# A change to a kernel

A Trainium2 kernel in raw Bass. Each change is traced through the code before it is run; then its result is given, and at the end why.

## The inputs

From the reference program:

~~~python
D_MODEL = 1024
BATCH = 1
SEQ = 512
DEPTH = 1
N_META = 16
D_SSD = D_MODEL
D_CONF = D_MODEL
D_MIX = D_SSD + D_CONF
SSD_HEADDIM = 64
SSD_HEADS = D_SSD // SSD_HEADDIM
SSD_GROUPS = 4
SSD_HPG = SSD_HEADS // SSD_GROUPS
SSD_STATE = 128
SSD_CONV = 4
SSD_CHUNK = 128
D_XBC = D_SSD + 2 * SSD_GROUPS * SSD_STATE
CONF_KERNEL = 31
D_IN = D_SSD + D_XBC + SSD_HEADS + 2 * D_CONF
PEER_HEADS = 8
PEER_NKEYS = 128
PEER_EXPERTS = PEER_NKEYS * PEER_NKEYS
PEER_DKEY = 256
PEER_TOPK = 16
PEER_BLOCK = 256
EPS = 1e-5
HEAD_DIM = 64
N_Q_HEADS = 8
N_KV_HEADS = 2
Q_REP = N_Q_HEADS // N_KV_HEADS
ATTN_WIDTH = N_Q_HEADS * HEAD_DIM
KV_WIDTH = N_KV_HEADS * HEAD_DIM
WINDOW = 128
ATTN_BLOCK = 128
N_GMLP_GROUPS = 8
GMLP_WIDTH = D_MODEL - ATTN_WIDTH
GMLP_GROUP_DIM = GMLP_WIDTH // N_GMLP_GROUPS
CHUNK = 128
MIX_WIDTH = ATTN_WIDTH + GMLP_WIDTH
IN_WIDTH = ATTN_WIDTH + 2 * KV_WIDTH + 2 * GMLP_WIDTH
N_EXPERTS = 32
TOP_K = 4
D_FF = D_MODEL
SWIGLU_LIMIT = 7.0
SWIGLU_ALPHA = 1.702
def setup_inputs(seed=0):
    out = dict(first_inputs(seed))
    for name, value in second_inputs(seed + 1).items():
        if name != "x":
            out[name + "_2"] = value
    return out
def setup_inputs(seed=0):
    import zlib
    import numpy as np
    out = dict(_drawn_inputs(seed))
    spreads = {}
    factors = {'ssd_conv_b': 2.778,
     'ssd_D': 10.657,
     'conf_conv_b': 3.146,
     'conf_ln_g': 2.779,
     'conf_ln_b': 5.152,
     'b_in_2': 3.62,
     'sinks_2': 49.815,
     'ln_v_g_2': 6.527,
     'ln_v_b_2': 24.121,
     'b_spatial_2': 4.153,
     'b_router_2': 4.347,
     'b_gate_2': 8.0,
     'b_up_2': 8.0,
     'b_down_2': 6.364,
     'ln2_b_2': 2.852,
     'ssd_norm_w': 2.751,
     'norm_ffn_w': 2.884,
     'b_out_2': 2.699}
    for name, (base, spread) in spreads.items():
        noise = np.random.default_rng([zlib.crc32(name.encode()), seed]).standard_normal(out[name].shape)
        drawn = base * np.exp(spread * noise) if base else spread * noise
        out[name] = __import__('jax').numpy.asarray(drawn.astype(out[name].dtype))
    for name, factor in factors.items():
        out[name] = (out[name] * factor).astype(out[name].dtype)
    return out
~~~

## The kernel

This version passes the check below. Parts that the changes do not touch are left out, as marked.

~~~python
from contextlib import ExitStack
import concourse.bass as bass
from concourse import mybir
F32 = mybir.dt.float32
F32R = mybir.dt.float32r
I32 = mybir.dt.int32
U32 = mybir.dt.uint32
BF16 = mybir.dt.bfloat16
ACT = mybir.ActivationFunctionType
ALU = mybir.AluOpType
AX = mybir.AxisListType
P = 128
D = 1024
KD = D // P
T = 512
M = T // P
META = 16
TA = T + META
HALF = TA // 2
EPS = 1e-5
D_XBC = 2048
HEADS = 16
GROUPS = 4
# ... lines 24 to 32 left out
def chained(eng, sem, start=0):
    n = [start]
    def step(ins):
        n[0] += 1
        ins.then_inc(sem, 1)
        eng.wait_ge(sem, n[0])
# ... lines 39 to 54 left out
    def sem(self, name):
        self.sems.append(self.nc.alloc_semaphore(f"{self.name}_{name}"))
        return self.sems[-1]
# ... lines 58 to 68 left out
            def _(pool):
                pool.memset(c.ident[:], 0.0).then_inc(made, 1)
                pool.memset(c.ones[:], 1.0).then_inc(made, 1)
                pool.wait_ge(made, 2)
                pool.affine_select(out=c.ident[:], in_=c.ident[:], compare_op=ALU.not_equal, fill=1.0, base=0,
                                   pattern=[[-1, P]], channel_multiplier=1).then_inc(made, 1)
                pool.affine_select(out=c.upper[:], in_=c.ones[:], compare_op=ALU.is_ge, fill=0.0, base=0,
                                   pattern=[[1, P]], channel_multiplier=-1).then_inc(made, 1)
                pool.iota(c.count_i[:], pattern=[[1, P]], base=0, channel_multiplier=0).then_inc(made, 1)
                pool.wait_ge(made, 5)
                pool.tensor_copy(c.count[:], c.count_i[:]).then_inc(made, 1)
                pool.wait_ge(made, 6)
# ... lines 81 to 83 left out
def stage_norm_in(nc, c, a):
    with Stage(nc, "norm") as s:
# ... lines 86 to 97 left out
        def part(i):
            m = (M, *range(M))[i // 2]
            n, at = (P, META + m * P) if m < M else (META, 0)
            return n, slice(4 * (i % 2), 4 * (i % 2) + 4), slice(at, at + n)
        with s.block() as block:
            @block.sync
            def _(sp):
                sp.dma_start(x[0:META, M, :], a["meta_tokens"]).then_inc(loaded[M], 16)
                for m in range(M):
                    sp.dma_start(x[:, m, :], tokens(a["x"][0])[:, m, :]).then_inc(loaded[m], 16)
                    if m == 0:
                        sp.dma_start(wn[:], a["norm_mix_w"]).then_inc(wn_in, 16)
                for i, at in enumerate(FIRST_COLUMNS):
                    sp.dma_start(first_weights(c, i), rows(a["w_in"][0])[:, :, at:at + P]).then_inc(c.w_in[i], 16)
            @block.scalar
            def _(act):
# ... lines 114 to 119 left out
                def scale(j, m):
# ... lines 121 to 164 left out
            def _(pe):
                i = 0
                for j, m in enumerate((M, *range(M))):
                    n = P if m < M else META
                    pe.wait_ge(scaled, 1 + j)
                    for h in range(2):
                        if i >= 4:
                            pe.wait_ge(copied, i - 3)
                        for k in range(4):
                            t = pe.transpose(tp[:, i % 4, k, 0:n], x[0:n, m, (4 * h + k) * P:(4 * h + k + 1) * P],
                                             c.ident[0:n, 0:n])
                        t.then_inc(turned, 1)
                        i += 1
def stage_project(nc, c, a):
# ... lines 179 to 194 left out
    with Stage(nc, "proj") as s:
# ... lines 196 to 222 left out
        consts_in = s.sem("consts_in")
# ... lines 224 to 240 left out
        with s.block() as block:
            @block.sync
            def _(sp):
                def load(n):
                    sp.dma_start(w[n % RING], w_in[:, :, column(n):column(n) + P]).then_inc(w_in_sem[n % RING], 16)
                assert tuple(column(n) for n in range(RING)) == FIRST_COLUMNS
                sp.dma_start(wdt[:], w_in[:, :, COL_DT:COL_DT + HEADS]).then_inc(consts_in, 16)
                sp.dma_start(dtb[:], a["ssd_dt_bias"].to_broadcast([P, HEADS])).then_inc(consts_in, 16)
                sp.dma_start(taps[:], a["conf_taps"]).then_inc(consts_in, 16)
                sp.dma_start(cbias[:], a["conf_conv_b"]).then_inc(consts_in, 16)
                sp.dma_start(xtaps[:], a["ssd_taps"]).then_inc(consts_in, 16)
                sp.dma_start(xbias[:], a["ssd_conv_b"]).then_inc(consts_in, 16)
                sp.dma_start(diag, a["conf_diag"][:, CUT:CK, :]).then_inc(diag_in, 16)
                for n in range(RING, JOBS):
                    sp.wait_ge(low, n - RING + 1)
                    load(n)
            @block.gpsimd
            def _(pool):
                for b in range(4):
                    pool.memset(raw[:, b, 0:CONV - 1], 0.0).then_inc(zeroed, 1)
                pool.wait_ge(dt_high, 1)
                pool.tensor_tensor(wdt_lo[:], wdt[:], wdt_hi[:].bitcast(F32), ALU.subtract).then_inc(dt_low, 1)
            @block.tensor
            def _(pe):
# ... lines 265 to 274 left out
                def turn_dt():
                    flat = dtT[:].rearrange("e h n -> e (h n)")
                    pe.wait_ge(*released(DT_TURN - 3))
                    for m in range(M + 1):
                        n, at = (META, 0) if m == 0 else (P, META + (m - 1) * P)
# ... lines 280 to 313 left out
            def _(act):
# ... lines 315 to 317 left out
                def silu(x):
                    act.wait_ge(conv_out, x + 1)
                    act.activation(c.xbcT[:, x, :], acc[:, x % 4, :], ACT.Silu).then_inc(silu_out, 1)
                def first_tap(i):
# ... lines 322 to 324 left out
                    act.activation(c.yT[:, KD + i, :], gated[:, i % 2, 0:T], ACT.Identity, scale=taps[:, i, 0:1],
                                   bias=cbias[:, i:i + 1])
                    act.activation(odd[:], gated[:, i % 2, 1:1 + T], ACT.Copy, scale=taps[:, i, 1:2]).then_inc(conv_tap, 1)
                for n in range(RING):
                    split(n)
                act.wait_ge(consts_in, 96)
                act.activation(wdt_hi[:], wdt[:], ACT.Copy).then_inc(dt_high, 1)
                act.wait_ge(zeroed, 6)
                for n in range(JOBS):
                    if n == DT_JOB:
                        act.wait_ge(dt_done, 1)
                        act.activation(dtT[:], ps[0:HEADS, 6:8, 0:HALF], ACT.Copy).then_inc(dt_out, 1)
                    if n == DT_TURN + 1:
                        act.wait_ge(dt_raw, 2)
                        act.activation(e2[:], e1[:], ACT.Exp, scale=-1.0).then_inc(dt_e, 1)
                        act.wait_ge(dt_e, 1)
                        act.activation(e3[:], e2[:], ACT.Ln, bias=1.0).then_inc(dt_l, 1)
# ... lines 342 to 351 left out
                    elif kind == "x":
# ... lines 353 to 356 left out
                        act.activation(acc[:, i % 4, :], raw[:, i % 4, 0:TA], ACT.Identity, scale=xtaps[:, i, 0:1],
                                       bias=xbias[:, i:i + 1]).then_inc(raw_tap, 1)
                    elif kind == "z":
                        act.activation(c.zT[:, i, :], ps[:, 2 * (n % 4), :], ACT.Silu).then_inc(z_out, 1)
# ... lines 361 to 372 left out
            def _(dve):
# ... lines 374 to 378 left out
                def dt_start():
                    dve.wait_ge(dt_turned, 1)
                    dtp = ps[:, 7, 0:16 * (M + 1)].rearrange("p (m h) -> p m h", m=M + 1)
                    bias = dtb[:].unsqueeze(1).to_broadcast([P, M, HEADS])
# ... lines 383 to 400 left out
                def low_part(n):
                    dve.wait_ge(high, n + 1)
                    dve.tensor_tensor(w_lo[:, n % RING, :, :], w[n % RING], w_hi[:, n % RING, :, :].bitcast(F32),
                                      ALU.subtract).then_inc(low, 1)
# ... lines 405 to 421 left out
                def long_conv(i, part):
# ... lines 423 to 425 left out
                    y = c.yT[:, KD + i, :]
# ... lines 427 to 438 left out
                def add_tail():
                    y = c.yT[:, KD + LAST, :]
# ... lines 441 to 450 left out
                dve.wait_ge(consts_in, 96)
# ... lines 452 to 468 left out
def stage_ssd(nc, c, a):
    CH = M + 1
    with Stage(nc, "ssd") as s:
        alog = s.sb("alog", [P, HEADS])
        dsk = s.sb("dsk", [P, KD])
        nw = s.sb("nw", [P, KD])
        acs = s.sb("acs", [P, CH, HEADS])
        keep = s.sb("keep", [P, CH, HEADS])
        dec = s.sb("dec", [P, CH, HEADS])
        xdt = [s.sb(f"xdt{i}", [P, HEADS, 64]) for i in range(2)]
        xw = s.sb("xw", [P, HEADS, 64])
        btok = s.sb("btok", [P, GROUPS, P])
        state = [s.sb(f"state{i}", [P, HEADS, 64]) for i in range(2)]
# ... lines 482 to 486 left out
        gam = s.sb("gam", [P, KD])
        bet = s.sb("bet", [P, KD])
        csq = s.sb("csq", [P, KD, T])
        crstd = s.sb("crstd", [P, M])
        X = s.ps("X", [P, 2, 512])
        R = s.ps("R", [P, 2, 4, P])
        CB = s.ps("CB", [P, 4, P])
        Y = s.ps("Y", [P, 2, 512])
        tot = s.ps("tot", [P, 512])
        alog_in, consts_in = s.sem("alog_in"), s.sem("consts_in")
        aneg, dta_ok, cs_done, cs_ok, w_exp, chain, dve_w = (
# ... lines 498 to 505 stand in the diff
            s.sem(n) for n in ("c_sum", "c_centred", "c_squared", "c_added", "c_sq_sum", "c_var", "c_root", "c_inv", "c_spread",
                               "c_normed", "c_done"))
        c_sums, y_sums = CB[:, 2, 0:M], CB[:, 3, 0:M * GROUPS]
        cs = CB[:, 0:2, 0:CH * HEADS]
        wide = [X[:, 0, :], X[:, 1, :], *(R[:, i, :, :].rearrange("p r t -> p (r t)") for i in range(2))]
        def cols(ch):
            return (0, META) if ch == 0 else (META + (ch - 1) * P, P)
        with s.block() as block:
            @block.sync
            def _(sp):
                sp.dma_start(alog[:], a["ssd_A_log"].to_broadcast([P, HEADS])).then_inc(alog_in, 16)
                sp.dma_start(dsk[:], a["ssd_D"]).then_inc(consts_in, 16)
                sp.dma_start(nw[:], a["ssd_norm_w"]).then_inc(consts_in, 16)
                sp.dma_start(gam[:], a["conf_ln_g"]).then_inc(consts_in, 16)
# ... lines 520 to 545 stand in the diff
                    for i in range(first, end):
# ... lines 547 to 557 stand in the diff
                        pe.wait_ge(s_ok, ch)
                    for h in range(2):
                        for k in range(4):
                            t = pe.transpose(X[0:n, h, k * P:(k + 1) * P], c.xbcT[:, 4 * h + k, at:at + n], c.ident[:])
                        t.then_inc(x_turned, 1)
                def new_state(ch):
                    n = cols(ch)[1]
                    pe.wait_ge(xw_ok, ch + 1)
                    pe.wait_ge(b_taken, ch + 1)
                    for g in range(GROUPS):
                        mm = pe.matmul(X[:, g // 2, (g % 2) * 256:(g % 2) * 256 + 256], btok[0:n, g, :],
                                       xw[0:n, 4 * g:4 * g + 4, :].rearrange("p h d -> p (h d)"), start=True, stop=True)
# ... lines 570 to 581 stand in the diff
                        pe.wait_ge(dve_w, n)
                    pe.matmul(CB[:, n % 2, :], c.xbcT[:, XT + g, at:at + P], c.xbcT[:, XT + 4 + g, at:at + P],
                              start=True, stop=True).then_inc(r_done, 1)
                def square_sums(n):
                    pe.wait_ge(squared, n + 1)
                    for k in range(2):
                        mm = pe.matmul(y_sums[:, n:n + 1], sq[:, n % 4, k, :], c.ones[:, 0:1], start=(k == 0), stop=(k == 1))
                    mm.then_inc(sums, 1)
                def turn_b(ch):
                    at, n = cols(ch)
                    pe.wait_ge(xdt_ok, ch + 1)
                    for g in range(GROUPS):
                        t = pe.transpose(X[0:n, 0, g * P:(g + 1) * P], c.xbcT[:, XT + g, at:at + n], c.ident[:])
                    t.then_inc(b_turned, 1)
                def conf_square_sums(m):
                    pe.wait_ge(c_added, KD - 1)
                    pe.matmul(c_sums[:, m:m + 1], csq[:, 0, m * P:m * P + P], c.ones[:, 0:1],
                              start=True, stop=True).then_inc(c_sq_sum, 1)
                def conf_spread():
                    pe.wait_ge(c_inv, 1)
                    for m in range(M):
                        mm = pe.matmul(tot[:, m * P:m * P + P], crstd[:, m:m + 1].to_broadcast([P, P]), c.ident[:],
# ... lines 604 to 620 stand in the diff
                    if n >= 2:
                        pe.wait_ge(y_taken, n - 1)
                    for r in range(4):
                        h = 4 * g + r
                        out = Y[64 * (r % 2):64 * (r % 2) + 64, n % 2, (r // 2) * P:(r // 2) * P + P]
# ... lines 626 to 631 stand in the diff
                        if g == 2:
                            turn(ch + 1)
                        if g == 3 and ch + 1 < M:
# ... lines 635 to 647 stand in the diff
                pe.wait_ge(inv, 1)
                pe.wait_ge(e_exp, 16)
                for g in range(GROUPS):
                    for m in range(M):
                        n = GROUPS * m + g
                        mm = pe.matmul(wide[g][:, m * P:m * P + P], rstd[:, n:n + 1].to_broadcast([P, P]), c.ident[:],
                                       start=True, stop=True)
                    mm.then_inc(spread, 1)
            @block.scalar
# ... lines 657 to 668 stand in the diff
                    ch, g = n // 4 + 1, n % 4
                    at = (ch - 1) * P
                    act.wait_ge(y_taken, n + 1)
                    if n >= 4:
                        act.wait_ge(sums, n - 3)
                    act.activation(sq[:, n % 4, :, :], c.yT[:, 2 * g:2 * g + 2, at:at + P], ACT.Square).then_inc(squared, 1)
# ... lines 675 to 683 stand in the diff
                    ch, g = n // 4 + 1, n % 4
                    for r in range(4):
                        h = 4 * g + r
                        ins = act.activation(lmat[:, n % 2, r, :], R[:, n % 2, r, :], ACT.Relu, scale=-1.0, bias=acs[:, ch, h:h + 1])
# ... lines 688 to 724 stand in the diff
                        dve.wait_ge(x_turned, 2 * ch + h + 1)
                        ins = dve.tensor_tensor(xdt[ch % 2][0:n, 8 * h:8 * h + 8, :],
                                                X[0:n, h, :].rearrange("p (h d) -> p h d", h=8),
                                                c.dt[0:n, ch, 8 * h:8 * h + 8].unsqueeze(2).to_broadcast([n, 8, 64]), ALU.mult)
# ... lines 729 to 745 stand in the diff
                    dve.wait_ge(r_done, n + 1)
                    if n >= 2:
                        dve.wait_ge(y_done, n - 1)
                    dve.tensor_tensor(cbm[:, n % 2, :], CB[:, n % 2, :], c.upper[:], ALU.mult).then_inc(dve_w, 1)
                    dve.wait_ge(q_exp, n + 1)
                    dve.tensor_tensor(cw[:, n % 2, :, :], cw[:, n % 2, :, :],
                                      c.xbcT[:, XT + 4 + g, at:at + P].unsqueeze(1).to_broadcast([P, 4, P]), ALU.mult)
                    dve.wait_ge(e_exp, n + 1)
                    dve.wait_ge(dve_w, n + 1)
                    dve.tensor_tensor(lmat[:, n % 2, :, :], lmat[:, n % 2, :, :],
                                      cbm[:, n % 2, :].unsqueeze(1).to_broadcast([P, 4, P]), ALU.mult).then_inc(w_ok, 1)
                def conf_centre(i):
                    y = c.yT[:, KD + i, :]
                    dve.wait_ge(c_sum, 1)
                    dve.scalar_tensor_tensor(out=y, in0=tot[:], scalar=-1.0 / D, in1=y,
                                             op0=ALU.mult, op1=ALU.add).then_inc(c_centred, 1)
                def conf_scale(i):
# ... lines 763 to 794 stand in the diff
                        ins = dve.scalar_tensor_tensor(out=c.yT[:, j, at - META:at - META + P],
                                                       in0=c.xbcT[:, j, at:at + P], scalar=dsk[:, j:j + 1],
                                                       in1=Y[:, n % 2, k * P:k * P + P], op0=ALU.mult, op1=ALU.add)
                    step(ins)
                    y = c.yT[:, 2 * g:2 * g + 2, at - META:at - META + P]
# ... lines 800 to 807 stand in the diff
                dve.reciprocal(rstd[:], rstd[:]).then_inc(inv, 1)
                for j in range(KD):
                    dve.wait_ge(spread, j // 2 + 1)
                    dve.scalar_tensor_tensor(out=c.yT[:, j, :], in0=c.yT[:, j, :], scalar=nw[:, j:j + 1],
# ... lines 812 to 815 left out
def stage_out_proj(nc, c, a):
    KT, RAW, RING = 2 * KD, 8, 6
    w_dram = rows(a["w_out"][0])
    with Stage(nc, "out1") as s:
# ... lines 820 to 832 left out
        with s.block() as block:
            @block.sync
            def _(sp):
                def load(k):
                    sp.dma_start(raw(k), w_dram[:, k, :]).then_inc(loaded[(k - OUT_AHEAD) % RAW], 16)
                for k in range(OUT_AHEAD, OUT_AHEAD + RAW):
                    load(k)
                sp.dma_start(c.h[:], tokens(a["x"][0])).then_inc(res_in, 16)
                for k in range(OUT_AHEAD + RAW, KT):
                    sp.wait_ge(w_low, k - RAW + 1)
                    load(k)
                for i in range(TILES_AHEAD):
                    sp.dma_start(quarter(c, i), a["peer_w_query"][i]).then_inc(c.tile_in[i], 16)
                sp.dma_start(quarter(c, TILES_AHEAD), a["norm_ffn_row"].to_broadcast([P, D])).then_inc(c.ffn_in, 16)
            @block.scalar
            def _(act):
                for k in range(KT):
                    if k == RING:
                        act.activation(c.rms[:, M:M + 1], c.ones[:, 0:1], ACT.Sqrt)
                    if k >= RING:
                        act.wait_ge(used, k - RING + 1)
                    act.activation(y_hi[:, k % RING, :], c.yT[:, k, :], ACT.Copy).then_inc(y_high, 1)
# ... lines 855 to 859 left out
                for m in range(M - 1):
                    v = c.rms[:, m:m + 1]
# ... lines 862 to 864 left out
                    act.activation(v, v, ACT.Sqrt).then_inc(rooted, 1)
# ... lines 866 to 900 left out
            def _(dve):
                for k in range(KT):
                    r = k % RING
                    dve.wait_ge(y_high, k + 1)
                    dve.tensor_tensor(y_lo[:, r, :], c.yT[:, k, :], y_hi[:, r, :].bitcast(F32),
                                      ALU.subtract).then_inc(y_low, 1)
                    dve.wait_ge(w_high, k + 1)
                    dve.tensor_tensor(w_lo[:, r, :], raw(k), w_hi[:, r, :].bitcast(F32),
                                      ALU.subtract).then_inc(w_low, 1)
# ... lines 910 to 914 left out
                def root(m):
                    v = c.rms[:, m:m + 1]
                    dve.wait_ge(squared, m + 1)
                    dve.tensor_scalar(v, v, 1.0 / D, EPS, ALU.mult, ALU.add).then_inc(meaned, 1)
# ... lines 919 to 924 left out
def stage_token_norm(nc, c, a, name, dst, dstT=None, centre=False, norm=True, row_w=None, row_b=None, col_w=None,
                     save=None, first=None):
    src = c.h
    with Stage(nc, name) as s:
# ... lines 929 to 940 left out
        with s.block() as block:
            @block.sync
            def _(sp):
                if row_w is not None:
                    sp.dma_start(rw[:], row_w.to_broadcast([P, D])).then_inc(w_in, 16)
                if row_b is not None:
                    sp.dma_start(rb[:], row_b.to_broadcast([P, D])).then_inc(w_in, 16)
                if col_w is not None:
                    sp.dma_start(cwt[:], col_w).then_inc(w_in, 16)
                if first is not None:
                    sp.dma_start(fw[:], first[1].to_broadcast([P, D])).then_inc(first_in, 16)
                if save is not None:
                    for m in range(M):
                        sp.wait_ge(scaled, m + 1)
                        sp.dma_start(tokens(save)[:, m, :], dst[:, m, :]).then_inc(saved, 16)
                    sp.wait_ge(saved, 16 * M)
            @block.scalar
            def _(act):
# ... lines 959 to 971 left out
                act.activation(stat[:, 1, :], stat[:, 1, :], ACT.Sqrt).then_inc(root, 1)
            @block.vector
            def _(dve):
                step = chained(dve, chain)
                if norm:
                    if centre:
                        dve.wait_ge(summed, M)
                        step(dve.tensor_scalar(stat[:, 0, :], stat[:, 0, :], 1.0 / D, None, ALU.mult))
                        for m in range(M):
                            dve.tensor_scalar(dst[:, m, :], src[:, m, :], stat[:, 0, m:m + 1], None,
                                              ALU.subtract).then_inc(centred, 1)
                    dve.wait_ge(squared, M)
                    dve.tensor_scalar(stat[:, 1, :], stat[:, 1, :], 1.0 / D, EPS, ALU.mult, ALU.add).then_inc(var, 1)
# ... lines 985 to 1016 left out
            def _(pe):
                if dstT is None:
                    return
                for i in range(2 * M):
                    m, h = i // 2, i % 2
                    if h == 0 and norm:
                        pe.wait_ge(scaled, m + 1)
                    if i >= 4:
                        pe.wait_ge(copied, i - 3)
                    for k in range(4):
                        t = pe.transpose(tp[:, i % 4, k, :], dst[:, m, (4 * h + k) * P:(4 * h + k + 1) * P], c.ident[:])
                    t.then_inc(turned, 1)
NQ = 2 * PH
G = 4
TD = T - P
# ... lines 1032 to 1037 left out
def stage_retrieve(nc, c, a):
    QT, R, H_BANKS = 4, 4, 4
# ... lines 1040 to 1051 left out
    with Stage(nc, "score") as s:
# ... lines 1053 to 1060 left out
        S = s.sb("S", [P, 2, 4, QT, NK])
# ... lines 1062 to 1096 left out
        with s.block() as block:
# ... lines 1098 to 1120 left out
            def _(pool):
                pool.wait_ge(x_low, 2 * M)
                pool.wait_ge(w_l, 1)
                for i in range(1, TILES):
                    pool.wait_ge(w_h, i + 1)
                    pool.tensor_tensor(w_lo[:, i % R, :], w[:, i % R, :], w_hi[:, i % R, :].bitcast(F32),
                                       ALU.subtract).then_inc(w_l, 1)
            @block.tensor
            def _(pe):
# ... lines 1130 to 1162 left out
                def product(i):
                    kind, n = order[i]
                    at = 0 if kind == "q" else P
# ... lines 1166 to 1253 left out
            def _(dve):
                step = chained(dve, chain)
                def scale(m):
# ... lines 1257 to 1349 left out
TB = 64
BATCHES = TD // TB
def stage_gate_matrix(nc, c, a):
    U = 4
    R = 4
# ... lines 1355 to 1359 left out
    with Stage(nc, "gates") as s:
# ... lines 1361 to 1394 left out
        with s.block() as block:
            @block.vector
            def _(dve):
# ... lines 1398 to 1402 left out
                with dve.Fori(0, BATCHES) as b:
                    for g in range(per * R):
                        u = g % R
                        at = dve.snap(b * TB + g * U)
# ... lines 1407 to 1423 left out
            def _(pool):
                pool.wait_ge(wd_h, 1)
                pool.tensor_tensor(wd_lo[:, 0, :], wd[:, 0, :], wd_hi[:, 0, :].bitcast(F32), ALU.subtract).then_inc(first_l, 1)
# ... lines 1427 to 1462 left out
            def _(act):
# ... lines 1464 to 1476 left out
                def distance(n):
                    if n >= 2:
                        act.wait_ge(tented, n - 1)
                    act.activation(far[:, n % 2, :], c.count[:], ACT.Abs, scale=-1.0,
                                   bias=c.idxT[:, 0, n * U + (U - 1):n * U + U]).then_inc(spread, 1)
                def tent(n):
                    at = n * U + (U - 1)
                    act.wait_ge(spread, n + 1)
                    act.activation(hot[:, n % R, 0, U - 1, :], far[:, n % 2, :], ACT.Relu, scale=minus[:, at:at + 1],
                                   bias=c.idxT[:, 2, at:at + 1]).then_inc(tented, 1)
# ... lines 1487 to 1561 left out
def stage_peer_experts(nc, c, a):
    U = 8
# ... lines 1564 to 1566 left out
    with Stage(nc, "experts") as s:
# ... lines 1568 to 1572 left out
        new = s.sb("new", [P, 2, TD])
# ... lines 1574 to 1847 left out
def stage_project2(nc, c, a):
    WIDE, RAWS, RING = 256, 4, 2
    ORDER = ("gate", "gate", "kv", "q", "q", "u", "u")
    with Stage(nc, "proj2") as s:
# ... lines 1852 to 1878 left out
        with s.block() as block:
            @block.sync
            def _(sp):
                sp.dma_start(rw[:], a["norm_final_w"].to_broadcast([P, D])).then_inc(rw_in, 16)
                for n in range(2, len(ORDER)):
                    if n >= 2 + RAWS:
                        sp.wait_ge(w_low, n - RAWS + 1)
                    sp.dma_start(w[:, n % RAWS, :, :], a["w_in_2"][n].rearrange("p (k n) -> p k n", k=KD)).then_inc(w_in[n], 16)
                    if n == 2:
                        sp.dma_start(rb[:], a["b_in_2_row"].to_broadcast([P, P + 512])).then_inc(rb_in, 16)
                        sp.dma_start(lg[:], a["ln_v_g_2"].to_broadcast([P, 512])).then_inc(rb_in, 16)
                        sp.dma_start(lb[:], a["ln_v_b_2"].to_broadcast([P, 512])).then_inc(rb_in, 16)
                        sp.dma_start(cb[:], a["b_in_2_col"]).then_inc(cb_in, 16)
# ... lines 1892 to 1941 left out
            def _(act):
# ... lines 1943 to 1950 left out
                def take(i):
                    out, t = chans[i]
                    act.wait_ge(c_done, i + 1)
                    act.activation(out, ps[:, 5 + i % 3, :], ACT.Identity if i < 6 else ACT.Gelu_apprx_tanh,
                                   bias=cb[:, t:t + 1]).then_inc(taken, 1)
# ... lines 1956 to 1987 left out
            def _(dve):
# ... lines 1989 to 1993 left out
                def scale(m):
# ... lines 1995 to 2043 left out
def stage_attention(nc, c, a):
# ... lines 2045 to 2047 left out
    with Stage(nc, "attn") as s:
# ... lines 2049 to 2055 left out
        S = s.ps("S", [P, 2, 4, W2])
        X = s.ps("X", [P, 2, 4, P])
# ... lines 2058 to 2066 left out
        with s.block() as block:
            @block.sync
            def _(sp):
                sp.dma_start(sink[:], a["sinks_2"].to_broadcast([P, AH]).rearrange("p (t j) -> p t j", t=2)).then_inc(sink_in, 16)
                sp.dma_start(wsT[:], a["w_spatial_2T"]).then_inc(ws_in, 16)
                bs = a["b_spatial_2"][0].rearrange("(k two) t -> two k t", two=2)
                for two in range(2):
                    sp.dma_start(bsb[64 * two:64 * two + 64, :, :],
                                 bs[two:two + 1].to_broadcast([64, 4, P])).then_inc(bs_in, 16)
                sp.dma_start(c.out_bias, a["b_out_2"].to_broadcast([P, D])).then_inc(bb_in, 16)
                sp.dma_start(c.out_pair, rows(a["w_out_2"])[:, 0:2, :]).then_inc(c.pair_in, 16)
            @block.gpsimd
            def _(pool):
                pool.memset(mask[:], 0.0).then_inc(masked, 1)
                pool.wait_ge(masked, 1)
                pool.affine_select(out=mask[:, 0:P], in_=mask[:, 0:P], compare_op=ALU.is_gt, fill=NEG, base=0,
                                   pattern=[[1, P]], channel_multiplier=-1).then_inc(masked, 1)
                pool.affine_select(out=mask[:, P:W2], in_=mask[:, P:W2], compare_op=ALU.is_ge, fill=NEG, base=0,
                                   pattern=[[-1, P]], channel_multiplier=1).then_inc(masked, 1)
                pool.wait_ge(ws_in, 16)
                pool.affine_select(out=wsT[:], in_=wsT[:], compare_op=ALU.is_ge, fill=0.0, base=0,
                                   pattern=[[0, GG], [1, P]], channel_multiplier=-1).then_inc(ws_ok, 1)
# ... lines 2089 to 2144 left out
            def _(act):
                def exps(i):
# ... lines 2147 to 2149 left out
                    for r in range(4):
                        act.activation(sc[:, b, r, lo:lo + width], sc[:, b, r, lo:lo + width], ACT.Exp,
                                       bias=top[:, b, 0, r:r + 1], accum_out=top[:, b, 2, r:r + 1])
# ... lines 2153 to 2236 left out
def stage_mix_route(nc, c, a):
# ... lines 2238 to 2240 left out
    with Stage(nc, "route") as s:
# ... lines 2242 to 2312 left out
        with s.block() as block:
# ... lines 2314 to 2476 left out
            def _(dve):
# ... lines 2478 to 2503 left out
                def scale(m):
# ... lines 2505 to 2594 left out
def stage_experts(nc, c, a, out):
# ... lines 2596 to 2600 left out
    with Stage(nc, "moe") as s:
# ... lines 2602 to 2605 left out
        bias = c.bias
# ... lines 2607 to 2625 left out
        X = s.ps("X", [P, 2, 4, P])
# ... lines 2627 to 3035 left out
            c.yT = c.sb(mixed, "yT", [P, 2 * KD, T])
# ... lines 3037 to 3077 left out
        self.ones = self.sb(ctx, "ones", [P, P])
        self.upper = self.sb(ctx, "upper", [P, P])
# ... lines 3080 to 3087 left out
        self.rms = self.sb(ctx, "rms", [P, M + 1])
# ... lines 3089 to 3114 left out
        self.bias = self.sb(ctx, "bias", [P, 2 * D], F32R)
# ... lines 3116 to 3123 left out
        self.dta = self.sb(ctx, "dta", [P, M + 1, HEADS])
# ... lines 3125 to 3154 left out
    cols = np.concatenate([heads, np.arange(AH * 64, 1792)])
# ... lines 3156 to 3163 left out
    bias = np.stack([v["b_gate_2"][0], v["b_up_2"][0]], 1)
# ... lines 3165 to 3187 left out
~~~

## The check

Each version is built for the chip and then run in the instruction-level simulator with its race detector on. The run must end, and the outputs must be finite and agree with the reference within bounds. A version can fail by a data race, a semaphore race, a deadlock, NaN or inf, wrong values, a read of memory that it has not written, or a refusal by the build. The simulator fills memory that was never written with NaN and refuses most reads of bytes that still belong to an earlier tile. The race detector takes semaphore waits and drains, with what follows from them, as order. Queue order serves between TensorE's matmuls and transposes, except in the row-tile case below; on another engine it does not order a compute instruction's write after an earlier compute instruction's read, whatever the distance. It also counts as data races, when nothing orders them, two engines on one PSUM bank and 32-partition quadrant, reads included; two matmuls from different row tiles of one tiling mode into one bank and quadrant; and two Pool instructions in which different Q7 cores both read or both write the same 16 partitions, the cores being counted from each operand's start partition. A wait on an engine's compute instruction covers its earlier compute instructions. Most reads of SBUF or PSUM bytes last written under another tensor's name are refused, padding included.

## Change 1, to the kernel above

~~~diff
--- before.py
+++ after.py
@@ -498,8 +498,10 @@
             s.sem(n) for n in ("aneg", "dta_ok", "cs_done", "cs_ok", "w_exp", "chain", "dve_w"))
         x_turned, b_turned, b_taken, xdt_ok, xw_ok = (
             s.sem(n) for n in ("x_turned", "b_turned", "b_taken", "xdt_ok", "xw_ok"))
-        r_done, r_read, e_exp, q_exp, w_ok = (s.sem(n) for n in ("r_done", "r_read", "e_exp", "q_exp", "w_ok"))
-        y_done, y_taken, st_done, s_ok = (s.sem(n) for n in ("y_done", "y_taken", "st_done", "s_ok"))
+        r_done, r_made, r_read, e_exp, q_exp, w_ok = (
+            s.sem(n) for n in ("r_done", "r_made", "r_read", "e_exp", "q_exp", "w_ok"))
+        y_done, y_taken, st_done, s_ok, s_aged = (
+            s.sem(n) for n in ("y_done", "y_taken", "st_done", "s_ok", "s_aged"))
         squared, sums, var, root, inv, spread, normed = (
             s.sem(n) for n in ("squared", "sums", "var", "root", "inv", "spread", "normed"))
         c_sum, c_centred, c_squared, c_added, c_sq_sum, c_var, c_root, c_inv, c_spread, c_normed, c_done = (
@@ -520,26 +522,6 @@
                 sp.dma_start(bet[:], a["conf_ln_b"]).then_inc(consts_in, 16)
                 for k in range(OUT_AHEAD):
                     sp.dma_start(quarter(c, k), rows(a["w_out"][0])[:, k, :]).then_inc(c.out_in[k], 16)
-            @block.gpsimd
-            def _(pool):
-                def weigh_x(ch):
-                    n = cols(ch)[1]
-                    pool.wait_ge(xdt_ok, ch + 1)
-                    if ch >= 1:
-                        pool.wait_ge(st_done, ch)
-                    pool.tensor_tensor(xw[0:n, :, :], xdt[ch % 2][0:n, :, :],
-                                       keep[0:n, ch, :].unsqueeze(2).to_broadcast([n, HEADS, 64]), ALU.mult).then_inc(xw_ok, 1)
-                    pool.wait_ge(xw_ok, ch + 1)
-                def conf_add(i):
-                    pool.wait_ge(c_squared, i + 1)
-                    pool.tensor_tensor(csq[:, 0, :], csq[:, 0, :], csq[:, i, :], ALU.add).then_inc(c_added, 1)
-                    pool.wait_ge(c_added, i)
-                weigh_x(0)
-                weigh_x(1)
-                weigh_x(2)
-                for i in range(1, KD):
-                    conf_add(i)
-                weigh_x(3)
             @block.tensor
             def _(pe):
                 def conf_sums(first, end):
@@ -547,11 +529,6 @@
                         mm = pe.matmul(tot[:], c.ones[:], c.yT[:, KD + i, :], start=(i == 0), stop=(i == KD - 1))
                     if end == KD:
                         mm.then_inc(c_sum, 1)
-                conf_sums(0, 2)
-                pe.wait_ge(dta_ok, 1)
-                dta = c.dta[:].rearrange("p c h -> p (c h)")
-                pe.matmul(cs[:, 0, :], c.upper[:], dta, start=True, stop=True)
-                pe.matmul(cs[:, 1, :], c.ones[:], dta, start=True, stop=True).then_inc(cs_done, 1)
                 def turn(ch):
                     at, n = cols(ch)
                     if ch > 0:
@@ -570,12 +547,15 @@
                     mm.then_inc(st_done, 1)
                 def decays(n):
                     ch, g = n // 4 + 1, n % 4
-                    at, _ = cols(ch)
                     if n >= 2:
                         pe.wait_ge(r_read, n - 1)
                     for r in range(4):
-                        pe.matmul(R[:, n % 2, r, :], c.dta[:, ch, 4 * g + r:4 * g + r + 1].to_broadcast([P, P]),
-                                  c.upper[:], start=True, stop=True)
+                        mm = pe.matmul(R[:, n % 2, r, :], c.dta[:, ch, 4 * g + r:4 * g + r + 1].to_broadcast([P, P]),
+                                       c.upper[:], start=True, stop=True)
+                    mm.then_inc(r_made, 1)
+                def inner(n):
+                    ch, g = n // 4 + 1, n % 4
+                    at, _ = cols(ch)
                     if n == 0:
                         pe.wait_ge(cs_ok, 2)
                     else:
@@ -604,17 +584,23 @@
                                        start=True, stop=True)
                     mm.then_inc(c_spread, 1)
                 turn(0)
-                conf_sums(2, 4)
+                conf_sums(0, 2)
+                pe.wait_ge(dta_ok, 1)
+                dta = c.dta[:].rearrange("p c h -> p (c h)")
+                pe.matmul(cs[:, 0, :], c.upper[:], dta, start=True, stop=True)
+                pe.matmul(cs[:, 1, :], c.ones[:], dta, start=True, stop=True).then_inc(cs_done, 1)
                 turn_b(0)
+                decays(0)
+                inner(0)
+                decays(1)
                 new_state(0)
-                conf_sums(4, KD)
+                conf_sums(2, 3)
                 turn(1)
-                decays(0)
+                inner(1)
                 turn_b(1)
+                conf_sums(3, 4)
                 for n in range(16):
                     ch, g = n // 4 + 1, n % 4
-                    if n + 1 < 16:
-                        decays(n + 1)
                     pe.wait_ge(w_ok, n + 1)
                     pe.wait_ge(xdt_ok, ch + 1)
                     pe.wait_ge(s_ok, ch)
@@ -626,6 +612,10 @@
                         pe.matmul(out, xdt[ch % 2][:, h, :], lmat[:, n % 2, r, :], start=True, stop=False)
                         mm = pe.matmul(out, state[ch % 2][:, h, :], cw[:, n % 2, r, :], start=False, stop=True)
                     mm.then_inc(y_done, 1)
+                    if n + 2 < 16:
+                        decays(n + 2)
+                    if n < 2:
+                        conf_sums(2 * n + 4, 2 * n + 6)
                     if ch < M:
                         if g == 0:
                             new_state(ch)
@@ -635,13 +625,15 @@
                             turn_b(ch + 1)
                     if n >= 3:
                         pe.wait_ge(dve_w, min(n + 2, 16))
-                        if n == 9:
+                        if n == 10:
                             pe.wait_ge(c_var, 1)
                         square_sums(n - 3)
-                    if n == 8:
+                    if n == 9:
                         for m in range(M):
                             conf_square_sums(m)
-                    if n == 11:
+                    if n + 2 < 16:
+                        inner(n + 2)
+                    if n == 12:
                         conf_spread()
                 for n in range(13, 16):
                     square_sums(n)
@@ -657,12 +649,11 @@
             def _(act):
                 act.wait_ge(alog_in, 16)
                 act.activation(alog[:], alog[:], ACT.Exp).then_inc(aneg, 1)
-                act.wait_ge(cs_ok, 2)
-                act.activation(keep[:], keep[:], ACT.Exp).then_inc(w_exp, 1)
-                act.activation(dec[:], dec[:], ACT.Exp).then_inc(w_exp, 1)
                 def take_b(ch):
                     n = cols(ch)[1]
                     act.wait_ge(b_turned, ch + 1)
+                    if ch >= 1:
+                        act.wait_ge(st_done, ch)
                     act.activation(btok[0:n, :, :], X[0:n, 0, :].rearrange("p (g n) -> p g n", g=GROUPS),
                                    ACT.Copy).then_inc(b_taken, 1)
                 def square(n):
@@ -675,9 +666,16 @@
                 def conf_square(i):
                     act.wait_ge(c_centred, i + 1)
                     act.activation(csq[:, i, :], c.yT[:, KD + i, :], ACT.Square).then_inc(c_squared, 1)
+                def conf_silu(i):
+                    act.wait_ge(c_normed, i + 1)
+                    y = c.yT[:, KD + i, :]
+                    act.activation(y, y, ACT.Silu, scale=gam[:, i:i + 1], bias=bet[:, i:i + 1]).then_inc(c_done, 1)
+                act.wait_ge(cs_ok, 2)
+                act.activation(keep[:], keep[:], ACT.Exp).then_inc(w_exp, 1)
                 take_b(0)
+                act.activation(dec[:], dec[:], ACT.Exp).then_inc(w_exp, 1)
                 for n in range(16):
-                    act.wait_ge(r_done, n + 1)
+                    act.wait_ge(r_made, n + 1)
                     if n >= 2:
                         act.wait_ge(y_done, n - 1)
                     act.activation(cw[:, n % 2, :, :], R[:, n % 2, :, :], ACT.Exp).then_inc(q_exp, 1)
@@ -688,37 +686,33 @@
                     ins.then_inc(r_read, 1)
                     act.wait_ge(r_read, n + 1)
                     act.activation(lmat[:, n % 2, :, :], lmat[:, n % 2, :, :], ACT.Exp, scale=-1.0).then_inc(e_exp, 1)
-                    if g == 0 and ch < M:
-                        take_b(ch)
                     if n >= 2:
                         square(n - 2)
-                    if 2 <= n < 6:
-                        conf_square(2 * n - 4)
-                        conf_square(2 * n - 3)
-                    if n == 10:
+                    if n == 1:
+                        take_b(1)
+                    if n >= 4 and g == 0 and ch < M:
+                        take_b(ch)
+                    if 4 <= n < 8:
+                        conf_square(2 * n - 8)
+                        conf_square(2 * n - 7)
+                    if n == 12:
                         act.wait_ge(c_var, 1)
                         act.activation(crstd[:], crstd[:], ACT.Sqrt).then_inc(c_root, 1)
+                act.wait_ge(consts_in, 64)
+                for i in range(4):
+                    conf_silu(i)
                 square(14)
+                conf_silu(4)
+                conf_silu(5)
                 square(15)
-                act.wait_ge(consts_in, 64)
+                act.activation(c.rms[:, M:M + 1], c.ones[:, 0:1], ACT.Sqrt)
                 act.wait_ge(var, 1)
                 act.activation(rstd[:], rstd[:], ACT.Sqrt).then_inc(root, 1)
-                for i in range(KD):
-                    act.wait_ge(c_normed, i + 1)
-                    y = c.yT[:, KD + i, :]
-                    act.activation(y, y, ACT.Silu, scale=gam[:, i:i + 1], bias=bet[:, i:i + 1]).then_inc(c_done, 1)
+                conf_silu(6)
+                conf_silu(7)
             @block.vector
             def _(dve):
                 step = chained(dve, chain)
-                dve.wait_ge(aneg, 1)
-                dve.scalar_tensor_tensor(out=c.dta[:], in0=c.dt[:], scalar=-1.0,
-                                         in1=alog[:].unsqueeze(1).to_broadcast([P, CH, HEADS]),
-                                         op0=ALU.mult, op1=ALU.mult).then_inc(dta_ok, 1)
-                dve.wait_ge(cs_done, 1)
-                step(dve.tensor_copy(acs[:].rearrange("p c h -> p (c h)"), cs[:, 0, :]))
-                step(dve.tensor_copy(dec[:].rearrange("p c h -> p (c h)"), cs[:, 1, :]))
-                dve.tensor_tensor(keep[:], dec[:], acs[:], ALU.subtract).then_inc(cs_ok, 2)
-                dve.wait_ge(w_exp, 2)
                 def take_x(ch):
                     n = cols(ch)[1]
                     for h in range(2):
@@ -729,17 +723,29 @@
                         if h == 0:
                             step(ins)
                     ins.then_inc(xdt_ok, 1)
-                def take_state(ch):
+                def weigh_x(ch):
+                    n = cols(ch)[1]
+                    dve.wait_ge(xdt_ok, ch + 1)
+                    if ch == 0:
+                        dve.wait_ge(w_exp, 1)
+                    else:
+                        dve.wait_ge(st_done, ch)
+                    dve.tensor_tensor(xw[0:n, :, :], xdt[ch % 2][0:n, :, :],
+                                      keep[0:n, ch, :].unsqueeze(2).to_broadcast([n, HEADS, 64]), ALU.mult).then_inc(xw_ok, 1)
+                def first_state():
+                    dve.wait_ge(st_done, 1)
+                    dve.tensor_copy(state[1][:], X[:].rearrange("p b (h d) -> p (b h) d", d=64)).then_inc(s_ok, 1)
+                def decay_state(ch):
+                    if ch == 1:
+                        dve.wait_ge(w_exp, 2)
+                    dve.wait_ge(s_ok, ch)
+                    dve.tensor_tensor(state[(ch + 1) % 2][:], state[ch % 2][:],
+                                      dec[:, ch, :].unsqueeze(2).to_broadcast([P, HEADS, 64]), ALU.mult).then_inc(s_aged, 1)
+                def add_state(ch):
+                    now = state[(ch + 1) % 2]
                     dve.wait_ge(st_done, ch + 1)
-                    new = X[:].rearrange("p b (h d) -> p (b h) d", d=64)
-                    old, now = state[ch % 2], state[(ch + 1) % 2]
-                    if ch == 0:
-                        dve.tensor_copy(now[:], new).then_inc(s_ok, 1)
-                        return
-                    dve.wait_ge(s_ok, ch)
-                    step(dve.tensor_tensor(now[:], old[:], dec[:, ch, :].unsqueeze(2).to_broadcast([P, HEADS, 64]),
-                                           ALU.mult))
-                    dve.tensor_tensor(now[:], now[:], new, ALU.add).then_inc(s_ok, 1)
+                    dve.wait_ge(s_aged, ch)
+                    dve.tensor_tensor(now[:], now[:], X[:].rearrange("p b (h d) -> p (b h) d", d=64), ALU.add).then_inc(s_ok, 1)
                 def prepare(n):
                     ch, g = n // 4 + 1, n % 4
                     at, _ = cols(ch)
@@ -763,32 +769,51 @@
                     y = c.yT[:, KD + i, :]
                     dve.wait_ge(c_spread, 1)
                     dve.tensor_tensor(y, y, tot[:], ALU.mult).then_inc(c_normed, 1)
+                def conf_add(i):
+                    dve.wait_ge(c_squared, i + 1)
+                    if i >= 2:
+                        dve.wait_ge(c_added, i - 1)
+                    dve.tensor_tensor(csq[:, 0, :], csq[:, 0, :], csq[:, i, :], ALU.add).then_inc(c_added, 1)
                 def conf_work(n):
-                    if n < 4:
-                        conf_centre(2 * n)
-                        conf_centre(2 * n + 1)
-                    if n == 9:
-                        dve.wait_ge(c_sq_sum, M)
-                        dve.tensor_scalar(crstd[:], c_sums, 1.0 / D, EPS, ALU.mult, ALU.add).then_inc(c_var, 1)
-                    if n == 11:
+                    if 2 <= n < 6:
+                        conf_centre(2 * n - 4)
+                        conf_centre(2 * n - 3)
+                    if 5 <= n < 9:
+                        for i in (2 * n - 10, 2 * n - 9):
+                            if i >= 1:
+                                conf_add(i)
+                    if n == 12:
                         dve.wait_ge(c_root, 1)
                         dve.reciprocal(crstd[:], crstd[:]).then_inc(c_inv, 1)
-                    if n >= 12:
-                        conf_scale(2 * n - 24)
-                        conf_scale(2 * n - 23)
+                    if n == 13:
+                        for i in range(4):
+                            conf_scale(i)
+                    if n == 14:
+                        conf_scale(4)
+                        conf_scale(5)
                 take_x(0)
-                take_state(0)
+                dve.wait_ge(aneg, 1)
+                dve.scalar_tensor_tensor(out=c.dta[:], in0=c.dt[:], scalar=-1.0,
+                                         in1=alog[:].unsqueeze(1).to_broadcast([P, CH, HEADS]),
+                                         op0=ALU.mult, op1=ALU.mult).then_inc(dta_ok, 1)
+                dve.wait_ge(cs_done, 1)
+                step(dve.tensor_copy(acs[:].rearrange("p c h -> p (c h)"), cs[:, 0, :]))
+                step(dve.tensor_copy(dec[:].rearrange("p c h -> p (c h)"), cs[:, 1, :]))
+                dve.tensor_tensor(keep[:], dec[:], acs[:], ALU.subtract).then_inc(cs_ok, 2)
+                weigh_x(0)
+                prepare(0)
+                first_state()
                 take_x(1)
-                prepare(0)
+                weigh_x(1)
                 dve.wait_ge(consts_in, 64)
                 for n in range(16):
                     ch, g = n // 4 + 1, n % 4
                     at, _ = cols(ch)
                     if n + 1 < 16:
                         prepare(n + 1)
-                    if g == 3 and ch < M:
-                        take_x(ch + 1)
-                    conf_work(n)
+                    if n == 10:
+                        dve.wait_ge(c_sq_sum, M)
+                        dve.tensor_scalar(crstd[:], c_sums, 1.0 / D, EPS, ALU.mult, ALU.add).then_inc(c_var, 1)
                     dve.wait_ge(y_done, n + 1)
                     for k in range(2):
                         j = 2 * g + k
@@ -800,8 +825,17 @@
                     dve.tensor_tensor(y, y, c.zT[:, 2 * g:2 * g + 2, at - META:at - META + P],
                                       ALU.mult).then_inc(y_taken, 1)
                     if ch < M:
+                        if g == 0:
+                            decay_state(ch)
                         if g == 1:
-                            take_state(ch)
+                            add_state(ch)
+                        if g == 2:
+                            take_x(ch + 1)
+                            if ch + 1 < M:
+                                weigh_x(ch + 1)
+                    conf_work(n)
+                conf_scale(6)
+                conf_scale(7)
                 dve.wait_ge(sums, 16)
                 dve.tensor_scalar(rstd[:], y_sums, 1.0 / 256, EPS, ALU.mult, ALU.add).then_inc(var, 1)
                 dve.wait_ge(root, 1)
~~~

### Trace

1. The diff, in order.
   - Semaphores: `r_made` and `s_aged` are new.
   - Pool block: removed. `weigh_x` (xw, xdt, keep) and `conf_add` (csq) leave Pool.
   - PE helpers: the early conf_sums and cs matmuls move. `decays` is split into `decays` (R, `r_made`) and `inner` (CB, `r_done`).
   - PE prologue: reordered.
   - PE loop: `decays(n + 2)` follows Y, `inner(n + 2)` follows the sums, and the conf steps come one trip later.
   - ACT: `take_b` waits `st_done`. The exps, conf_square and Silus move, and a Sqrt into `c.rms[:, M:M+1]` is added.
   - DVE: `weigh_x`, `first_state`, `decay_state`, `add_state` and `conf_add` are added, and the prologue and conf schedule change.

2. Does the prologue deadlock?
   - PE `turn(0)` has no wait. DVE `take_x(0)` needs x_turned 1 and 2, giving xdt_ok 1. DVE then writes dta after aneg.
   - PE writes cs after dta_ok. DVE copies acs and dec, then `.then_inc(cs_ok, 2)`.
   - PE `turn_b(0)` needs xdt_ok 1; `decays(0)` gives r_made 1; `inner(0)` needs cs_ok 2; `decays(1)` gives r_made 2.
   - ACT exponentiates keep (w_exp 1), runs `take_b(0)`, exponentiates dec (w_exp 2), then starts n=0 on r_made 1.
   - DVE `weigh_x(0)` needs w_exp 1, giving xw_ok 1. `prepare(0)` needs r_done 1, q_exp 1 and e_exp 1, all reachable.
   - PE `new_state(0)` needs xw_ok 1 and b_taken 1. `first_state` gives s_ok 1, which `turn(1)` needs. `inner(1)` needs dve_w 1, from `prepare(0)`. `take_x(1)` gives xdt_ok 2 for `turn_b(1)`.
   - Every wait has an earlier supplier.

3. Trip n=0.
   - PE needs w_ok 1, xdt_ok 2 and s_ok 1, all set. `decays(2)` needs r_read 1.
   - `new_state(1)` needs xw_ok 2 (DVE before its loop, on st_done 1) and b_taken 2. The latter is `if n == 1: take_b(1)`; ACT trip 1 needs only r_made 2, and `if n >= 2` skips y_done and square.
   - `inner(2)` waits dve_w 2, from `prepare(1)`, which needs r_done 2 from the prologue. This trip closes.

4. R banks. ACT reads bank n%2 after `act.wait_ge(r_made, n + 1)`. `decays(n + 2)` writes it again after r_read n+1, attached to the last Relu; that wait also covers the earlier cw Exp. acs is complete because ACT waited cs_ok 2. cw and lmat reuse keeps y_done n-1. No collision.

5. CB is 4 × 128 × 4 = 2048 bytes, one bank, holding cs, the products, c_sums and y_sums. The Trainium skill's PSUM page guards by bank and quadrant, so could a sum meet a DVE read of the bank?
   - At PE trip n the sums wait dve_w n+2, so `prepare(n + 1)` has read CB. The next DVE product read needs r_done n+3, from `inner(n + 2)`, issued later.
   - Trip 9: dve_w 11, square_sums(6), the four conf sums, then inner(11).
   - DVE trip 10: prepare(11) waits r_done 12, then c_sums is read after c_sq_sum 4.
   - PE trip 10 touches only Y and R, plus X through turn(4), before `c_var` 1; square_sums(7) comes after it.
   - Trips 0 to 2 have only `inner`, which waits dve_w itself.
   - The last sums, 13 to 15, follow dve_w 16; DVE reads y_sums after sums 16. The bank stays ordered.

6. Does a first_mm clear break an open group? In CB the two k matmuls of square_sums are consecutive and the other groups are single. The tot group runs i = 0,1 | 2 | 3 | 4,5 (n=0) | 6,7 (n=1), with other banks between. Its start is only at i=0 and its stop at 7, so clearing is harmless.

7. Conf chain.
   - c_sum comes at PE trip 1. DVE centres 0..7 in trips 2..5; ACT squares 0..7 in trips 4..7, needing c_centred from DVE two trips back.
   - DVE adds 1 in trip 5, 2,3 in 6, 4,5 in 7 and 6,7 in 8. `conf_add(i)` waits c_squared i+1 and, from 2, c_added i-1, so the in-place chain is ordered. PE trip 9 needs c_added 7, available after DVE trip 8, which needs only y_done 9.
   - c_var is from DVE trip 10. ACT takes the root in trip 12 and DVE inverts in conf_work(12). PE waits c_inv at the end of trip 12, after inner(14) and decays(14).
   - DVE trip 12 needs prepare(13), hence r_done 14, from inner(13) in PE trip 11. No cycle.
   - conf_spread overwrites tot after c_inv, a DVE increment later than all the centre reads. conf_scale follows c_spread; c_squared 8 was already waited, so the old yT reads and writes are ordered.

8. State buffers.
   - `decay_state(1)` writes state[0] from state[1], after w_exp 2 and s_ok 1.
   - `decay_state(2)` at DVE trip 4 overwrites state[1]: PE's reads of it end with y_done 4 and y_done 5 has been waited; decay_state(1)'s own read is covered by `dve.wait_ge(s_aged, ch)` in add_state(1).
   - `decay_state(3)` at trip 8 follows y_done 9 likewise. s_ok becomes 1, 2, 3, 4 as the consumers count.

9. xw and xdt.
   - weigh_x(1), (2) and (3) wait st_done 1, 2, 3 before overwriting xw; (2) runs at DVE trip 2 and (3) at trip 6. keep was ordered by the earlier w_exp 1.
   - take_x(2) overwrites xdt[0], which weigh_x(0) read. DVE issue order does not close that, but PE waited xw_ok 1 before new_state(0) and DVE waited st_done 1.
   - take_x(3) overwrites xdt[1]: Y of chunk 1 ended with y_done 4, and weigh_x(1) is covered through st_done 2. The final take_x(4) is like it, through st_done 3.

10. X and btok.
    - new_state(ch) follows b_taken, and turn_b follows xdt_ok, so ACT and DVE reads of X are finished.
    - add_state reads at g==1, turn(ch+1) waits s_ok at g==2, and take_x follows at the end of DVE's g==2 trip.
    - take_b(2) and (3) at ACT trips 4 and 8 come before the conf_squares and feed new_state there. Their added st_done wait protects btok. Ordered.

11. ACT tail.
    - conf_silu 0..3 need c_normed 4 from DVE trip 13; 4 and 5 need trip 14. square(14) needs sums 12, from PE trip 14; square(15) needs sums 13, from trip 15. `consts_in` 64 is four DMAs of 16 and means full completion.
    - DVE issues conf_scale(6) and (7) before waiting sums 16, so neither waits on a later ACT step.
    - The Sqrt into c.rms reads ones and writes a column that stage_out_proj also fills that way; its printed uses are ACT writes only. No bad read follows from it.
    - PE's final spread overwrites X and R after inv 1 and e_exp 16, past their readers.

12. Legality. The moved multiplies and adds are SBUF operands starting at partition 0 on DVE. add_state and first_state have one PSUM input each. Each moved increment sits on an engine instruction. Two more semaphores are needed; the total in use cannot be formed from the printed lines.

13. Weighing: no wait lacks a supplier and no reuse was found unordered. The riskiest access is the c_sums read of the shared CB bank; `if n == 10: pe.wait_ge(c_var, 1)`, with inner(11) before and inner(12) after it, closes that. The forecast is a pass, with the omitted lines and the semaphore budget as residual risk.

Verdict before the run: it passes the check (chance of passing: 89 in 100).

### Result

The version passed the check. It also gave the right result on a Trainium2 chip.

## Why change 1 passed

A near version failed with a data race:

~~~text
PsumBankConflict: PSUM bank conflict (core 0): DVE READ(ssd_CB) and the earlier PE WRITE(ssd_CB) both use PSUM bank 4, partitions 0-31, and nothing orders them: the earlier instruction is PE instruction #2090 and engine DVE is only synchronized with PE instructions through #2087.
Prior Instruction I-3644 :  PE Matmult wait:S[ssd_dve_w]>=12 out=[dt.float32@ssd_CB_set:[[512, 128], [1, 128]]] in=[dt.float32@all_xbcT_set+6736:[[8448, 128], [1, 128]], dt.float32@all_xbcT_set+4624:[[8448, 128], [1, 128]]] start_tensor_calc=True stop_tensor_calc=True tile_size=(128, 128) tile_position=(0, 0)  update:S[ssd_r_done]++1
[cut]
~~~

From that version to this one:

~~~diff
--- before.py
+++ after.py
@@ -626,5 +626,5 @@
                     if n >= 3:
                         pe.wait_ge(dve_w, min(n + 2, 16))
-                        if n == 11:
+                        if n == 10:
                             pe.wait_ge(c_var, 1)
                         square_sums(n - 3)
@@ -783,7 +783,4 @@
                             if i >= 1:
                                 conf_add(i)
-                    if n == 10:
-                        dve.wait_ge(c_sq_sum, M)
-                        dve.tensor_scalar(crstd[:], c_sums, 1.0 / D, EPS, ALU.mult, ALU.add).then_inc(c_var, 1)
                     if n == 12:
                         dve.wait_ge(c_root, 1)
@@ -815,4 +812,7 @@
                     if n + 1 < 16:
                         prepare(n + 1)
+                    if n == 10:
+                        dve.wait_ge(c_sq_sum, M)
+                        dve.tensor_scalar(crstd[:], c_sums, 1.0 / D, EPS, ALU.mult, ALU.add).then_inc(c_var, 1)
                     dve.wait_ge(y_done, n + 1)
                     for k in range(2):
~~~

The weak point is the single PSUM bank `CB`, which holds `inner`'s products, `c_sums` and `y_sums`. The Trainium skill's PSUM page says to guard by bank and quadrant, whatever the address; the message applies the same rule.

In the near version PE waited `c_var` only at `n == 11`, while DVE read `c_sums` in `conf_work(10)`. In trip 10 PE therefore ran `square_sums(7)` and `inner(12)` with nothing making them follow that read. The message's write waits `ssd_dve_w` >= 12 and updates `ssd_r_done`, which fits `inner(12)`. `prepare(11)` supplies that wait, and it precedes the `c_sums` read.

DVE knew PE through #2087, likely the last transpose of `turn(4)`, which `take_x(4)` waits for. Two matmuls of `square_sums(7)` and then `inner(12)` make #2090. The message does not name the DVE instruction; `c_sums` is the likely one, because `prepare(12)` waits `r_done` 13.

Here `if n == 10:` puts `pe.wait_ge(c_var, 1)` before both writes. The read also moves ahead of `dve.wait_ge(y_done, n + 1)`, which shortens PE's wait. From the code the PE line alone would seem to order the pair; that was not run.

The trace in hindsight. The forecast was right. Steps 5 and 13 decided it: step 5 names the shared bank, the `c_var` wait, `inner(11)` before the read and `square_sums(7)` after it, and step 13 adds `inner(12)` after it.

False steps:
- Step 3, "ACT trip 1 needs only r_made 2": it also needs r_read 2, and its `take_b(1)` needs b_turned 2 and st_done 1, all supplied.
- Step 7, "needs only y_done 9": DVE trip 8 also needs prepare(9)'s r_done, q_exp and e_exp 10, c_squared 8 and s_ok 3, all supplied.
- Step 10, "take_b(2) and (3) at ACT trips 4 and 8 come before the conf_squares": this holds for take_b(2) only. The conf_squares run in ACT trips 4 to 7, so take_b(3) at trip 8 comes after them; its order is not harmed.
- Step 11, "square(14) needs sums 12, from PE trip 14; square(15) needs sums 13, from trip 15": `n - 3` gives 11 from trip 13 and 12 from trip 14.

Step 12 left the semaphore total open; the pass settles that the build accepts it.

To carry over. When small results share a PSUM bank with a product pipeline and the issue distance changes, check that the wait covering each small read stands before the first later matmul into that bank, including the product issued ahead in the same trip.
